# A change to a kernel

A Trainium2 kernel in raw Bass. Each change is traced through the code before it is run; then its result is given, and at the end why.

## The inputs

From the reference program:

~~~python
D_MODEL = 1024
BATCH = 1
SEQ = 512
DEPTH = 1
GLA_HEADS = 4
GLA_DK = D_MODEL // 2 // GLA_HEADS
GLA_DV = D_MODEL // GLA_HEADS
GLA_QK_W = GLA_HEADS * GLA_DK
GLA_V_W = GLA_HEADS * GLA_DV
GLA_GATE_RANK = 16
GLA_GATE_NORMALIZER = 16.0
GLA_LOG_GATE_MIN = -0.5
GLA_CHUNK = 64
SWA_HEADS = 8
SWA_KV_HEADS = 2
SWA_HEAD_DIM = 128
SWA_Q_W = SWA_HEADS * SWA_HEAD_DIM
SWA_KV_W = SWA_KV_HEADS * SWA_HEAD_DIM
SWA_WINDOW = 128
SWA_BLOCK = 128
ROPE_THETA = 10000.0
D_FF = -(-8 * D_MODEL // (3 * 256)) * 256
NORM_EPS = 1e-6
IN_SPLITS = (GLA_QK_W, GLA_QK_W, GLA_V_W, GLA_V_W, GLA_GATE_RANK, GLA_GATE_RANK,
             SWA_Q_W, SWA_KV_W, SWA_KV_W, D_MODEL, D_MODEL)
D_IN = sum(IN_SPLITS)
MEM_LEN = 256
DA_HEADS = 8
DA_HEAD_DIM = 64
DA_QK = DA_HEADS * 2 * DA_HEAD_DIM
DA_V = DA_HEADS * 2 * DA_HEAD_DIM
Q_BLOCK = 128
SSD_EXPAND = 2
SSD_INNER = SSD_EXPAND * D_MODEL
SSD_HEAD_DIM = 64
SSD_HEADS = SSD_INNER // SSD_HEAD_DIM
SSD_GROUPS = 4
SSD_STATE = 128
def setup_inputs(seed=0):
    out = dict(first_inputs(seed))
    for name, value in second_inputs(seed + 1).items():
        if name != "x":
            out[name + "_2"] = value
    return out
def setup_inputs(seed=0):
    import zlib
    import numpy as np
    out = dict(_drawn_inputs(seed))
    spreads = {}
    factors = {'gla_gate_bias_fwd': 8.0,
     'gla_gate_bias_bwd': 8.0,
     'gla_out_norm_g': 5.75,
     'swa_q_norm_g': 8.0,
     'swa_k_norm_g': 8.0,
     'swa_sinks': 8.0,
     'norm_ffn_g': 2.925,
     'ffn1_pre_g_2': 4.055,
     'ffn1_post_g_2': 5.74,
     'mix_pre_g_2': 2.84,
     'mix_post_g_2': 4.493,
     'b_gate_2': 8.0,
     'da_lambda_q1_2': 4.701,
     'da_lambda_k1_2': 8.0,
     'da_subln_g_2': 20.886,
     'ssd_conv_b_2': 4.117,
     'ssd_norm_g_2': 15.7,
     'xa_pre_g_2': 5.467,
     'xa_post_g_2': 25.931,
     'mem_norm_g_2': 3.531,
     'ffn2_pre_g_2': 40.06,
     'ffn2_post_g_2': 200.0,
     'ssd_D_2': 8.0}
    for name, (base, spread) in spreads.items():
        noise = np.random.default_rng([zlib.crc32(name.encode()), seed]).standard_normal(out[name].shape)
        drawn = base * np.exp(spread * noise) if base else spread * noise
        out[name] = __import__('jax').numpy.asarray(drawn.astype(out[name].dtype))
    for name, factor in factors.items():
        out[name] = (out[name] * factor).astype(out[name].dtype)
    return out
~~~

## The kernel

This version passes the check below. Parts that the changes do not touch are left out, as marked.

~~~python
from contextlib import ExitStack
import numpy as np
import concourse.bass as bass
from concourse import mybir
F32 = mybir.dt.float32
F32R = mybir.dt.float32r
ACT = mybir.ActivationFunctionType
ALU = mybir.AluOpType
AX = mybir.AxisListType.X
P = 128
S = 512
D = 1024
KC = D // P
EPS = 1e-6
SUBLN_EPS = 1e-5
EXP_LN_SET = "natural_log_exp_and_others"
# ... lines 17 to 22 left out
SSD_GROUPS, SSD_HEADS, SSD_P, SSD_STATE = 4, 32, 64, 128
# ... lines 24 to 27 left out
LINE = 32
def small_layout():
    cols, at = {}, 0
# ... lines 31 to 40 left out
        cols[name] = (at, n)
# ... lines 42 to 46 left out
def alloc(nc, ctx, c):
    def sb(name, shape, dt=F32):
        return ctx.enter_context(nc.sbuf_tensor(name, shape, dt))
    c.x = sb("x_res", [P, KC, S])
    c.h_hi = sb("h_hi", [P, KC, S], F32R)
    c.h_lo = sb("h_lo", [P, KC, S], F32R)
# ... lines 53 to 61 left out
    c.acc = [ctx.enter_context(nc.psum_tensor(f"acc{i}", [P, S], F32)) for i in range(2)]
    c.loaded = [ctx.enter_context(nc.semaphore(f"w_loaded{i}")) for i in range(2)]
    c.hi_done = ctx.enter_context(nc.semaphore("w_hi_done"))
    c.lo_done = ctx.enter_context(nc.semaphore("w_lo_done"))
# ... lines 66 to 71 left out
    at = SMALL[name][0] + k
# ... lines 73 to 80 left out
def stream_loads(c, sp, stream, following, after=None):
# ... lines 82 to 117 left out
def multiply_tile(c, pe, i, k0, t, parts, cols=slice(0, S), norm=None, between=None, keep=False):
    wait_bank_free(c, pe, i, t)
    first_chunk = 0
    for p, source in enumerate(parts):
        k = k0 + p
        chunks = c.stream.units[k % c.stream.n][0]
        pe.wait_ge(c.lo_done, c.unit + i * c.stream.n + k + 1)
        for j in range(chunks):
            if norm is not None:
                norm.ready(pe, first_chunk + j)
            mm = multiply_chunk(c, pe, k, t, j, source, cols, p == 0 and j == 0, p == len(parts) - 1 and j == chunks - 1)
            if j == chunks - 1 and not keep:
                mm.then_inc(c.used, 1)
            if between is not None:
                between(first_chunk + j)
        first_chunk += chunks
# ... lines 134 to 165 left out
    sb = lambda name, shape, dt=F32: ctx.enter_context(c.nc.sbuf_tensor(tag + name, shape, dt))
    ps = lambda name: ctx.enter_context(c.nc.psum_tensor(tag + name, [P, S], F32))
    sem = lambda name: ctx.enter_context(c.nc.semaphore(tag + name))
# ... lines 169 to 176 left out
    def __init__(self, c, ctx, gain, in_bank, places=None):
        sb, ps, sem = local(c, ctx)
# ... lines 179 to 183 left out
        self.places = places
        self.total, self.log_done, self.rstd_done, self.normed_done, self.hi_done = (
            sem("total"), sem("log_done"), sem("rstd_done"), sem("normed"), sem("h_hi"))
        self.lo_done = [sem("h_lo_even"), sem("h_lo_odd")]
# ... lines 188 to 226 left out
        sb, ps, sem = local(c, ctx)
        self.x, self.hi, self.lo, self.chunks = x, hi, lo, x.shape[1]
        self.hi_done, self.lo_done = sem("split_hi"), [sem("split_lo_even"), sem("split_lo_odd")]
# ... lines 230 to 243 left out
class MemoryNorm:
    def __init__(self, c, ctx, gain, source, hi, lo):
        sb, ps, sem = local(c, ctx)
        self.c, self.gain, self.source, self.hi, self.lo = c, gain, source, hi, lo
        self.mem, self.sq = sb("mem", [P, KC, MEM]), sb("mem_sq", [P, KC, MEM])
        self.rstd, self.mean = sb("mem_rstd", [P, MEM]), ps("mem_mean")
        self.loaded, self.steps, self.total, self.log_done, self.rstd_done, self.hi_done = (
            sem("mem_in"), sem("mem_steps"), sem("mem_total"), sem("mem_log"), sem("mem_rstd"), sem("mem_hi"))
    def on_sync(self, sp):
        sp.dma_start(self.mem[:], self.source).then_inc(self.loaded, 16)
    def on_gpsimd(self, pool):
        n = [0]
        def step(ins):
            n[0] += 1
            ins.then_inc(self.steps, 1)
            pool.wait_ge(self.steps, n[0])
# ... lines 260 to 282 left out
        sb, ps, sem = local(c, ctx)
# ... lines 284 to 286 left out
        self.hi_done, self.lo_done = sem("h_hi"), sem("h_lo")
# ... lines 288 to 302 left out
        at = t
# ... lines 304 to 320 left out
        self.done, self.first = done, first
# ... lines 322 to 334 left out
        sb, ps, sem = local(c, ctx)
# ... lines 336 to 457 left out
def post_norm_stage(c, y, gain, halved, store=None):
    nc = c.nc
    with ExitStack() as ctx:
        sb, ps, sem = local(c, ctx)
        rstd, part, sq = sb("rstd", [P, S]), sb("part", [P, 4, S]), sb("sq", [P, 2, S])
# ... lines 463 to 515 left out
def front_stage(c, ctx, inputs, gate_inputs, y_hi, y_lo):
    sb, ps, sem = local(c, ctx)
    x_in, small_in, ones_in, ident_in = inputs
    w_lr, up_in, keep_in, masks_in = gate_inputs
    H = GLA_HEADS
# ... lines 521 to 527 left out
    v_tok = sb("v_tok", [P, NT, 2 * P])
# ... lines 529 to 542 left out
        sem("low"), sem("lr"), sem("z"), sem("clamped"), sem("softplus"), sem("gate_scaled"), sem("cum"))
# ... lines 544 to 574 left out
    def _(pe):
        raw = [(y_hi, y_lo)]
        h = [(c.h_hi, c.h_lo)]
        def unit(i, u):
            multiply_tile(c, pe, 0, 6 * i + u, 6 * i + u, raw if i == 0 else h,
                          norm=Ready(h_lo_done, 0) if (i, u) == (1, 0) else None)
        def low():
# ... lines 582 to 698 left out
    def _(act):
# ... lines 700 to 747 left out
        def y_split(i):
# ... lines 749 to 829 left out
    def _(dve):
# ... lines 831 to 843 left out
        def norm(k):
# ... lines 845 to 886 left out
        def mask(i):
# ... lines 888 to 892 left out
        def make_states(i):
            dve.wait_ge(kv_done, i + 1)
            kv = lambda bank, half: b[bank][:, half * 2 * P:(half + 1) * 2 * P]
            steps = (((0, None, kv(2, 0)), (1, 1, kv(2, 1)), (2, 2, kv(3, 0))),
# ... lines 897 to 913 left out
        def y_split(i):
# ... lines 915 to 1009 left out
class Attention:
    def __init__(self, c, ctx, keys, maps, dv, scale, bias, turns=2, places=None):
        sb, ps, sem = local(c, ctx)
        self.c, self.keys, self.maps, self.dv, self.scale, self.bias = c, keys, maps, dv, scale, bias
        self.width = max(n for _, n in keys) * P
        self.at = []
        at = 0
# ... lines 1017 to 1022 left out
            places = ([[sb(f"s{par}_{m}", [P, at * P]) for m in range(maps)] for par in range(2)], sb("pt", [P, at, P]))
        self.s, self.pt = places
# ... lines 1025 to 1042 left out
    def score_tile(self, pe, g, j, parts):
        n, m = divmod(j, self.maps)
        first, count = self.keys[n]
# ... lines 1046 to 1091 left out
    def outputs(self, pe, g, v_tok):
        pe.wait_ge(self.pt_done, self.turns + (g + 1) * NT)
        pe.wait_ge(self.y_free, (g + 1) * self.dv)
        for e in range(self.dv):
            for n in range(NT):
                first, count = self.keys[n]
# ... lines 1098 to 1103 left out
        sb, ps, sem = local(c, ctx)
# ... lines 1105 to 1135 left out
def swa_stage(c, ctx, y_hi, y_lo, tables, y_gla, part):
    sb, ps, sem = local(c, ctx)
    bias, cos, sin, rot = sb("bias", [P, 3 * P]), sb("cos", [P, S]), sb("sin", [P, S]), sb("rot", [P, P])
    keys = swa_keys()
# ... lines 1140 to 1144 left out
    v, v_tok, sink_exp = sb("v", [P, S]), sb("v_tok", [P, NT, P]), sb("sink_exp", [P, 2, NT])
# ... lines 1146 to 1150 left out
    v_turned, v_done, sink_done, hi_done, chain, sinks_in = (
# ... lines 1152 to 1345 left out
def gated_stage(c, ctx, branches, per, prior, out_hi, out_lo, out, gate_bias=None, whole=None):
    sb, ps, sem = local(c, ctx)
    sig, total, term = sb("sig", [P, S]), sb("total", [P, 2, S]), sb("term", [P, S])
    sum_done, hi_done, lo_done, chain = sem("sum"), sem("hi"), sem("lo"), sem("vector_chain")
# ... lines 1350 to 1352 left out
    split = Split(c, ctx, *whole) if whole is not None else None
# ... lines 1354 to 1374 left out
    def _(act):
# ... lines 1376 to 1378 left out
        def body(i, last):
            for t, b, u, a in tiles():
# ... lines 1381 to 1388 left out
                if b == nb - 1 and out_hi is not None:
                    act.wait_ge(sum_done, per * i + t + 1)
                    act.activation(out_hi[:, bass.ds(per * i + t, 1), :], total[:, t % 2, :],
                                   ACT.Copy).then_inc(hi_done, 1)
        rounds_of(c, act, body)
    @block.vector
    def _(dve):
        if split is not None:
            split.on_vector(dve)
        def body(i, last):
            n = [0]
            for t, b, u, a in tiles():
# ... lines 1401 to 1406 left out
                if b == 0 and before is None:
                    dve.tensor_tensor(whole, sig[:], c.acc[1][:], ALU.mult).then_inc(c.acc_free[1], 1)
                    final = None
                else:
                    dve.tensor_tensor(term[:], sig[:], c.acc[1][:], ALU.mult).then_inc(c.acc_free[1], 1)
# ... lines 1412 to 1416 left out
                if b == nb - 1:
# ... lines 1418 to 1421 left out
                    if out_hi is not None:
                        at = bass.ds(per * i + t, 1)
                        dve.wait_ge(hi_done, per * i + t + 1)
                        dve.tensor_tensor(out_lo[:, at, :], total[:, t % 2, :], out_hi[:, at, :].bitcast(F32),
                                          ALU.subtract).then_inc(lo_done, 1)
                        dve.wait_ge(lo_done, per * i + t + 1)
        rounds_of(c, dve, body)
LAM_INIT = 0.2
GH = SSD_HEADS // SSD_GROUPS
SUM, MINUS_SUM, DT, TO_END, WHOLE = range(5)
class SsdSteps:
    def __init__(self, c, ctx, tok, scratch, w_dt, keep_in, last_in, banks, places):
        H = SSD_HEADS
        sb, ps, sem = local(c, ctx)
        self.c, self.tok, self.scratch, self.sources = c, tok, scratch, (w_dt, keep_in[0:H, :], last_in)
# ... lines 1437 to 1442 left out
        self.tables_in, self.hi_done, self.lo_done, self.projected = (
            sem("tables"), sem("hi"), sem("lo"), sem("projected"))
# ... lines 1445 to 1452 left out
    def store(self, sp):
        sp.wait_ge(self.dve_done, 9)
        sp.dma_start(self.scratch.rearrange("g j h s -> (g j h) s"), self.sums[:]).then_inc(self.stored, 16)
    def project(self, pe, between):
        pe.wait_ge(self.lo_done, 1)
# ... lines 1458 to 1465 left out
    def turn(self, pe):
        H = SSD_HEADS
# ... lines 1468 to 1472 left out
    def last_rows(self, pe):
        H = SSD_HEADS
        pe.wait_ge(self.tok_done, 1)
        pe.matmul(self.whole[:, 0:NT * H], self.last[:], self.by_tok[:], start=True, stop=True).then_inc(self.whole_done, 1)
    def split_weights(self, act):
        act.wait_ge(self.tables_in, 48)
        act.activation(self.hi[:], self.raw[:], ACT.Copy).then_inc(self.hi_done, 1)
# ... lines 1480 to 1490 left out
    def tables(self, act):
        tok, H = self.tok, SSD_HEADS
        act.preload_act_table_set(EXP_LN_SET)
        act.wait_ge(self.turn_done, 2)
        act.activation(self.by_tok[:], self.turned[0][:, 0:NT * H], ACT.Copy).then_inc(self.tok_done, 1)
        act.wait_ge(self.tok_done, 1)
        act.activation(tok[:, :, SUM], self.grouped(self.by_tok[:]), ACT.Copy).then_inc(self.tok_done, 1)
        act.activation(tok[:, :, MINUS_SUM], self.grouped(self.by_tok[:]), ACT.Copy, scale=-1.0).then_inc(self.tok_done, 1)
        act.activation(tok[:, :, DT], self.grouped(self.turned[1][:, 0:NT * H]), ACT.Copy).then_inc(self.tok_done, 1)
        act.wait_ge(self.whole_done, 1)
        act.activation(tok[:, :, WHOLE], self.grouped(self.whole[:, 0:NT * H]), ACT.Exp).then_inc(self.tok_done, 1)
        act.wait_ge(self.dve_done, 10)
        act.activation(tok[:, :, TO_END], tok[:, :, TO_END], ACT.Exp).then_inc(self.tok_done, 1)
# ... lines 1504 to 1507 left out
    def split_weights_lo(self, dve):
        dve.wait_ge(self.hi_done, 1)
        dve.tensor_tensor(self.lo[:], self.raw[:], self.hi[:].bitcast(F32), ALU.subtract).then_inc(self.lo_done, 1)
# ... lines 1511 to 1514 left out
    def steps(self, dve):
        e, u, v = self.e, self.u, self.v
        dve.wait_ge(self.act_done, 3)
        self._step(dve, dve.tensor_scalar(u, e, 1.0, None, ALU.add))
        dve.wait_ge(self.act_done, 4)
        self._step(dve, dve.scalar_tensor_tensor(e, u, -1.0, e, ALU.mult, ALU.add))
        self._step(dve, dve.reciprocal(u, u))
        self._step(dve, dve.scalar_tensor_tensor(e, e, 1.0, u, ALU.add, ALU.mult))
        self._step(dve, dve.tensor_tensor(v, v, e, ALU.add))
        self._step(dve, dve.scalar_tensor_tensor(self.dt[:], self.x, 0.0, v, ALU.max, ALU.add))
        self._step(dve, dve.tensor_scalar(u, self.dt[:], self.a_neg[:], -1.0, ALU.mult, ALU.mult))
        self._step(dve, dve.tensor_tensor_scan(self.sums[:], self.keep[:], u, 0.0, ALU.mult, ALU.add))
# ... lines 1527 to 1539 left out
def branch_stage(c, ctx, places, y_hi, y_lo, causal, gain, part, steps):
    sb, ps, sem = local(c, ctx)
    H = DA_HEADS
    mask = sb("mask", [P, S])
# ... lines 1544 to 1546 left out
    v_tok = sb("v_tok", [P, 2, NT, P])
# ... lines 1548 to 1553 left out
    v_turned, squared, total, rstd_done, y_done, hi_done, lo_done, chain, scaled, v_done = (
        sem("v_turned"), sem("squared"), sem("total"), sem("rstd"), sem("y"), sem("y_hi"), sem("y_lo"),
        sem("vector_chain"), sem("scaled"), sem("v_tok"))
    norm = Norm(c, ctx, gain, True, [att.s[1][m][:, n * S:(n + 1) * S] for m in range(2) for n in range(2)])
    steps = SsdSteps(c, ctx, *steps, (*att.score, *att.turn),
# ... lines 1559 to 1564 left out
    def _(sp):
        sp.dma_start(mask[:], causal).then_inc(tables_in, 16)
        steps.load(sp)
        n = c.stream.n
        for k in range(n):
# ... lines 1570 to 1573 left out
            sp.wait_ge(c.lo_done, c.unit + k + 1)
            load_unit(c, sp, k % 2, chunks, src(0))
        sp.wait_ge(steps.stored, 16)
# ... lines 1577 to 1647 left out
    def _(act):
        def take(g, name, to):
            k = places[name, g]
            wait_tile(c, act, 0, k)
            act.activation(to[:, g % 2, :], c.acc[k % 2][:], ACT.Copy).then_inc(c.acc_free[k % 2], 1)
        def take_v_tok(g):
            act.wait_ge(v_turned, g + 1)
            act.activation(v_tok[:, g % 2], mixed[:], ACT.Copy).then_inc(mixed_free, 1)
# ... lines 1656 to 1665 left out
        def y_split(g):
            act.wait_ge(y_done, g + 1)
            act.activation(y_hi[:, g, :], y[:], ACT.Copy).then_inc(hi_done, 1)
        def weights_hi(g, name):
            split_hi(c, act, 0, places[name, g])
        def gate(g):
# ... lines 1672 to 1675 left out
            act.activation(part[:, g, :], c.acc[k % 2][:], ACT.Sigmoid, bias=bias).then_inc(c.acc_free[k % 2], 1)
# ... lines 1677 to 1714 left out
    def _(dve):
# ... lines 1716 to 1724 left out
        dve.tensor_tensor(lam[:, 7:8], lam[:, 5:6], lam[:, 6:7], ALU.subtract).then_inc(lam_done, 1)
        dve.wait_ge(lam_done, 2)
        dve.wait_ge(tables_in, 16)
        def weights(g):
# ... lines 1729 to 1739 left out
            for n in range(NT):
                at = slice(att.at[n] * P, (att.at[n] + n + 1) * P)
                s1, s2 = (att.s[par][m][:, at] for m in range(2))
# ... lines 1743 to 1745 left out
        def normed_output(g):
            dve.wait_ge(rstd_done, g + 1)
            if g > 0:
                dve.wait_ge(lo_done, g)
# ... lines 1750 to 1753 left out
        def y_split(g):
            dve.wait_ge(hi_done, g + 1)
            dve.tensor_tensor(y_lo[:, g, :], y[:], y_hi[:, g, :].bitcast(F32), ALU.subtract).then_inc(lo_done, 1)
        def weights_lo(g, name):
            split_lo(c, dve, 0, places[name, g])
        def product(j):
# ... lines 1760 to 1762 left out
            dve.tensor_tensor(part[:, j, :], part[:, j, :], c.acc[k % 2][:], ALU.mult).then_inc(c.acc_free[k % 2], 1)
            weights_lo(j, "value")
        for g in range(H):
# ... lines 1766 to 1775 left out
            if g > 0:
                y_split(g - 1)
            if g == 4:
                steps.split_weights_lo(dve)
            weights_lo(g, "gate")
        steps.argument(dve)
        normed_output(H - 1)
        y_split(H - 1)
        for j in range(2):
            product(j)
        steps.steps(dve)
        for j in range(2, 5):
            product(j)
        steps.to_end(dve)
        for j in range(5, KC):
            product(j)
def scan_units(a):
    order = [(n, g) for g in range(SSD_GROUPS) for n in ("b", "c", *(f"{n}{j}" for j in range(GH // 2) for n in "xz"))]
    index = {"b": 0, "c": 1, **{f"x{j}": 2 + j for j in range(4)}, **{f"z{j}": 6 + j for j in range(4)}}
# ... lines 1795 to 1802 stand in the diff
    xs, zs = sb("xs", [P, 2, S]), sb("z_silu", [P, 2, S])
    b_, c_, b_tok = sb("b", [P, S]), sb("c", [P, S]), sb("b_tok", [P, NT, P])
# ... lines 1805 to 1812 stand in the diff
    b_turned, b_tok_done, cb_raw, cb_done = sem("b_turned"), sem("b_tok"), sem("cb_raw"), sem("cb")
    turned, x_dt, x_end, state_raw, states = sem("x_turned"), sem("x_dt"), sem("x_end"), sem("state_raw"), sem("states")
    cut_done, decayed, pair_decayed, weighed = sem("cut"), sem("decay"), sem("pair_decay"), sem("m")
    off_done, diag_done, moved_done, skip_done, joined, y_done = (
        sem("off"), sem("diag"), sem("moved"), sem("skip"), sem("joined"), sem("y"))
    squared, total, log_done, rstd_done, y_out_done = sem("squared"), sem("total"), sem("log"), sem("rstd"), sem("y_out")
    block = ctx.enter_context(c.nc.Block())
    at = lambda t: slice(t * P, (t + 1) * P)
# ... lines 1821 to 1823 left out
    rate = lambda i, j, kind, n: tok[:, i, kind, 0:n, 2 * j:2 * j + 2].unsqueeze(3).to_broadcast([P, n, 2, SSD_P])
    @block.sync
    def _(sp):
        def load_rows(p):
            s, (i, j) = p % 2, divmod(p, GP)
            sp.dma_start(rows[:, s], scratch[i, j].unsqueeze(0).to_broadcast([P, 2, S])).then_inc(rows_in[s], 16)
            for h in range(2):
                sp.dma_start(pair_rows[64 * h:64 * h + 64, s, :],
                             scratch[i, j, h].unsqueeze(0).to_broadcast([64, S])).then_inc(rows_in[s], 16)
        behind = {places[f"x{j + 1}", i] if j + 1 < GP else places["b", i + 1]: GP * i + j
                  for i in range(G) for j in range(GP) if GP * i + j + 2 < GP * G}
        sp.dma_start(mask[:], c.fwd_mask).then_inc(mask_in, 16)
# ... lines 1836 to 1838 left out
        for k in range(n):
            ahead, unit = (c.stream, k + 2) if k + 2 < n else (c.following, k + 2 - n)
            chunks, src = ahead.units[unit]
            sp.wait_ge(c.lo_done, c.unit + k + 1)
# ... lines 1843 to 1847 left out
    def _(pe):
# ... lines 1849 to 1899 left out
        def between(behind):
            def steps(chunk):
                for step, n in behind.get(chunk, ()):
                    step(n)
            return steps
# ... lines 1905 to 1928 left out
    def _(act):
        def take(name, i):
            n, k = CONV.index(name), places[name, i]
            wait_tile(c, act, 0, k)
            if 6 * i + n >= 2:
                act.wait_ge(convolved, 6 * i + n - 1)
            act.activation(u[:, n % 2, 3:], c.acc[k % 2][:], ACT.Copy).then_inc(taken, 1)
            act.activation(conv[:, n % 2, :], c.acc[k % 2][:], ACT.Identity, scale=small("ssd_conv_w_2", 24 * i + 18 + n),
                           bias=small("ssd_conv_b_2", 6 * i + n)).then_inc(c.acc_free[k % 2], 1)
            split_hi(c, act, 0, k)
        def silu(name, i):
            n = CONV.index(name)
            act.wait_ge(convolved, 6 * i + n + 1)
# ... lines 1942 to 1948 left out
            act.activation(to, conv[:, n % 2, :], ACT.Silu).then_inc(silued, 1)
        def z_silu(j, i):
# ... lines 1951 to 1954 left out
            act.activation(zs[:, j % 2, :], c.acc[k % 2][:], ACT.Silu).then_inc(c.acc_free[k % 2], 1)
# ... lines 1956 to 1958 left out
        def decays(p):
# ... lines 1960 to 1963 left out
            for h in range(2):
                for t in range(NT):
                    ins = act.activation(decay[:, h, at(t)], rows[:, p % 2, h, at(t)], ACT.Exp,
                                         bias=tok[:, i, MINUS_SUM, t, 2 * j + h:2 * j + h + 1])
# ... lines 1968 to 1971 left out
        def square(p):
# ... lines 1973 to 1975 left out
            act.activation(sq[:], y_out[:, p, :], ACT.Square).then_inc(squared, 1)
# ... lines 1977 to 1983 left out
        def gate(g):
# ... lines 1985 to 1987 left out
            act.activation(gates[:, g, :], c.acc[k % 2][:], ACT.Sigmoid, bias=bias).then_inc(c.acc_free[k % 2], 1)
        act.wait_ge(padded, 1)
        for i in range(G):
# ... lines 1991 to 1996 left out
            act.activation(b_tok[:], pb[:], ACT.Copy).then_inc(b_tok_done, 1)
            if i > 0:
                square(GP * i - 1)
            for j in range(GP):
# ... lines 2001 to 2004 left out
                act.preload_act_table_set(EXP_LN_SET)
# ... lines 2006 to 2014 left out
        gate(2)
        act.preload_act_table_set(EXP_LN_SET)
        root(G - 1)
# ... lines 2018 to 2023 stand in the diff
        def convolve(name, i):
            n = CONV.index(name)
            dve.wait_ge(taken, 6 * i + n + 1)
            wait_evacuated(c, dve, 0, places[name, i])
            for k in (2, 1, 0):
                ins = dve.scalar_tensor_tensor(conv[:, n % 2, :], u[:, n % 2, k:k + S], small("ssd_conv_w_2", 24 * i + 6 * k + n),
                                               conv[:, n % 2, :], ALU.mult, ALU.add)
                if k:
                    n_[0] += 1
                    ins.then_inc(chain, 1)
                    dve.wait_ge(chain, n_[0])
                else:
                    ins.then_inc(convolved, 1)
        def low(name, i):
            split_lo(c, dve, 0, places[name, i])
        def mask_cb(i):
            dve.wait_ge(cb_raw, i + 1)
            dve.tensor_tensor(cb[:], pb[:].rearrange("p (t l) -> p t l", t=NT),
                              mask[:].unsqueeze(1).to_broadcast([P, NT, P]), ALU.mult).then_inc(cb_done, 1)
        def cut(p):
            i, j = divmod(p, GP)
            dve.wait_ge(rows_in[p % 2], 48 * (p // 2 + 1))
            for h in range(2):
                by_chunk = rows[:, p % 2, h].rearrange("p (t l) -> p t l", t=NT)
                ins = dve.tensor_tensor(by_chunk, by_chunk, tok[:, i, SUM, :, 2 * j + h:2 * j + h + 1].to_broadcast([P, NT, P]), ALU.min)
# ... lines 2049 to 2068 left out
        def make_states(p):
# ... lines 2070 to 2074 left out
            for t in (1, 2):
                dve.wait_ge(states, 5 * p + (1 if t == 1 else 3))
                for h in range(2):
                    cols, r = slice(SSD_P * h, SSD_P * (h + 1)), 2 * j + h
                    dve.scalar_tensor_tensor(state[:, t, cols], state[:, t - 1, cols], tok[:, i, WHOLE, t, r:r + 1],
                                             pst[:, t * P + SSD_P * h:t * P + SSD_P * (h + 1)],
                                             ALU.mult, ALU.add).then_inc(states, 1)
        def finish(p):
# ... lines 2083 to 2090 left out
            dve.scalar_tensor_tensor(y_out[:, p, :], xs[:, j % 2, :], small("ssd_D_2", p), pd[:],
                                     ALU.mult, ALU.add).then_inc(skip_done, 1)
        def normed_output(i):
            dve.wait_ge(rstd_done, i + 1)
            dve.wait_ge(squared, GP * (i + 1))
            for p in range(GP * i, GP * (i + 1)):
                dve.scalar_tensor_tensor(y_out[:, p, :], y_out[:, p, :], small("ssd_norm_g_2", p), rstd[:],
# ... lines 2098 to 2101 left out
        for i in range(G):
            p = GP * i
            low("b", i)
            convolve("b", i)
            if i > 0:
                finish(p - 1)
# ... lines 2108 to 2115 stand in the diff
                low(f"z{j}", i)
                if j == 0:
                    mask_cb(i)
                scale_x(p + j)
# ... lines 2120 to 2123 left out
        low("gate", 0)
        finish(GP * G - 1)
        low("gate", 1)
        low("gate", 2)
        low("gate", 3)
# ... lines 2129 to 2134 stand in the diff
            pool.wait_ge(moved_done, p + 1)
            pool.wait_ge(skip_done, p + 1)
            pool.tensor_tensor(y_out[:, p, P:], y_out[:, p, P:], moved[:, P:], ALU.add).then_inc(joined, 1)
            pool.wait_ge(joined, p + 1)
# ... lines 2139 to 2156 stand in the diff
    def _(sp):
        memory.on_sync(sp)
        stream_loads(c, sp, c.stream, c.following)
# ... lines 2160 to 2178 stand in the diff
        lows(dve, 0)
        for g in range(KC):
            split_lo(c, dve, 0, 2 * g)
            wait_tile(c, dve, 0, 2 * g + 1)
            dve.tensor_tensor(gates[:, g, :], gates[:, g, :], c.acc[g % 2][:], ALU.mult).then_inc(c.acc_free[g % 2], 1)
            wait_evacuated(c, dve, 0, g)
            dve.tensor_tensor(part[:, g, :], part[:, g, :], gates[:, g, :], ALU.add).then_inc(sum_done, 1)
            split_lo(c, dve, 0, 2 * g + 1)
    @block.gpsimd
# ... lines 2188 to 2197 stand in the diff
    heads = range(1, XA_HEADS)
    order = ([("k", 0, e) for e in range(2)] + [("mo", t) for t in range(KC)] + [("v", 0, e) for e in range(2)]
             + [(n, g, e) for g in heads for n in "kv" for e in range(2)]
             + [("q", g, e) for g in range(XA_HEADS) for e in range(2)]
             + [("xo", t) for t in range(4)] + [("xo", t, n) for n in range(2) for t in range(4, KC)])
    def source(name, n, *rest):
        if name in ("mo", "xo"):
            return a["w_mix_out_2" if name == "mo" else "w_xo"][n]
        return a["w_xa"][n // 2, 6 * (n % 2) + 2 * "kvq".index(name) + rest[0]]
    return [(KC, lambda i, u=u: source(*u)) for u in order], {u: k for k, u in enumerate(order)}
def last_down_units(a, name, parts):
    order = list(range(6)) + [6, 7, 6, 7]
    return [(e - b, lambda i, t=t, b=b, e=e: a[name][t, :, b * P:e * P]) for t in order for b, e in parts]
class Squares:
    def __init__(self, c, ctx, total, firsts, cols, slots):
        sb, ps, sem = local(c, ctx)
        self.c, self.total, self.firsts, self.slots, self.cols = c, total, firsts, slots, cols
        self.sq = sb("sq", [P, 2 * S])
        self.squared, self.summed = sem("squared"), sem("summed")
    def place(self, n):
        w = self.cols[n].stop - self.cols[n].start
        at = n % self.slots[n]
        return self.sq[:, at * w:(at + 1) * w]
    def square(self, act, n, x):
        if n in self.firsts:
            act.wait_ge(self.summed, n)
            act.activation(self.total[:, self.cols[n]], x, ACT.Square).then_inc(self.summed, 1)
# ... lines 2225 to 2227 left out
    def gather(self, eng, n):
        if n in self.firsts:
            return
        eng.wait_ge(self.squared, n + 1 - sum(f <= n for f in self.firsts))
        eng.wait_ge(self.summed, n)
        at = self.total[:, self.cols[n]]
        eng.tensor_tensor(at, at, self.place(n), ALU.add).then_inc(self.summed, 1)
def tail_stage(c, streams, places, parts, at, mem_h, y, gains, out):
    s_cross, s_up, s_down = streams
# ... lines 2237 to 2245 left out
    with ExitStack() as ctx:
        sb, ps, sem = local(c, ctx)
# ... lines 2248 to 2251 left out
        heads_hi, heads_lo, keys, v_tok, v, q, s0, s1, pt = at
# ... lines 2253 to 2261 left out
        v_turned, v_done, hi_done, chain = sem("v_turned"), sem("v_tok"), sem("y_hi"), sem("vector_chain")
        mean_y, log_y, rooted_y, mean_x, log_x, rooted_x = (
            sem("mean_y"), sem("log_y"), sem("root_y"), sem("mean_x"), sem("log_x"), sem("root_x"))
        t_done, x_done, h_hi_done, h_lo_done = sem("t"), [sem("x_even"), sem("x_odd")], sem("h_hi"), sem("h_lo")
# ... lines 2266 to 2280 left out
        def part(dve, n, j):
# ... lines 2282 to 2286 left out
            cols = norm_cols[n]
# ... lines 2288 to 2290 left out
        def add(eng, n, j):
            eng.wait_ge(t_done, KC * n + j + 1)
            at = c.x[:, j, norm_cols[n]]
            eng.tensor_tensor(at, at, t_place(n, j), ALU.add).then_inc(x_done[j % 2], 1)
# ... lines 2295 to 2299 left out
        def take_lo(dve, n, j):
            dve.wait_ge(h_hi_done, KC * n + j + 1)
            dve.wait_ge(x_done[j % 2], x_count(n, j))
            gain, cols = xa_pre if n == 0 else ffn_pre, norm_cols[n]
            dve.scalar_tensor_tensor(c.h_lo[:, j, cols], c.x[:, j, cols], vec(c, gain, j),
                                     c.h_hi[:, j, cols].bitcast(F32), ALU.mult, ALU.subtract).then_inc(h_lo_done, 1)
# ... lines 2306 to 2311 left out
        def root_of_y(act, n):
# ... lines 2313 to 2315 left out
            cols = norm_cols[n]
            act.activation(root_y[:, cols], banks[n], ACT.Ln, scale=1.0 / D, bias=c.eps[:, 0:1]).then_inc(log_y, 1)
# ... lines 2318 to 2340 left out
        def _(pe):
            mem, h = [(mem_hi, mem_lo)], [(c.h_hi, c.h_lo)]
# ... lines 2343 to 2351 left out
            def memory(n, g, e, behind={}):
# ... lines 2353 to 2399 left out
            def xo_chunks(n, chunks):
                k = XO0 + n
                if chunks[0] == 0:
                    wait_bank_free(c, pe, 0, k)
                    pe.wait_ge(c.lo_done, c.unit + k + 1)
# ... lines 2405 to 2433 left out
            for n, m in ((1, 0), (0, 1), (1, 1)):
                for j in range(KC):
                    if n == 1 and m == 0 and j == 0:
                        wait_bank_free(c, pe, 0, 1)
                        pe.wait_ge(c.lo_done, c.unit + 2)
# ... lines 2439 to 2444 left out
            with pe.Fori(1, FFC) as i:
                multiply_tile(c, pe, i, 0, 0, h)
                multiply_tile(c, pe, i, 1, 1, h)
            enter(down_phase)
            per = len(parts)
            for n in range(6):
                multiply_tile(c, pe, 0, n * per, n, sources, norm=None if n else Ready(hid_lo_done, 0))
            for m in range(2):
                for n in range(2):
                    k = 6 + 2 * m + n
                    multiply_tile(c, pe, 0, k * per, k, sources, HALVES[m],
# ... lines 2456 to 2458 left out
        def _(act):
            def take(u):
# ... lines 2461 to 2463 left out
                to = keys[:, g, e, :] if n == "k" else v[:, g % 2, e, :]
                if n == "v" and g >= 2:
                    act.wait_ge(v_turned, g - 1)
                act.activation(to, c.acc[k % 2][:, 0:MEM], ACT.Copy).then_inc(c.acc_free[k % 2], 1)
            def take_v_tok(g):
                act.wait_ge(v_turned, g + 1)
                act.activation(v_tok[:, g], v_bank[:], ACT.Copy).then_inc(v_done, 1)
            def take_heads(g):
                for e in range(2):
                    act.wait_ge(att.outs, 2 + 2 * g + e + 1)
                    act.activation(heads_hi[:, 2 * g + e, :], att.out[e][:], ACT.Copy).then_inc(hi_done, 1)
            def split_merged(n):
                act.activation(heads_hi[:, n, :], y[:, n, :], ACT.Copy).then_inc(merged_hi, 1)
            def weights(u):
                split_hi(c, act, 0, places[u])
            def steps(n, first, end):
# ... lines 2480 to 2485 stand in the diff
                split_merged(n)
            take(("k", 0, 0))
            weights(("k", 0, 0))
# ... lines 2489 to 2498 left out
            order = [("v", 0, 0), ("v", 0, 1)] + [(n, g, e) for g in range(1, XA_HEADS) for n in "kv" for e in range(2)]
            for m, u in enumerate(order):
                take(u)
# ... lines 2502 to 2512 stand in the diff
                    take_heads(g - 2)
                if g > 0:
                    att.exponentials(act, g - 1, (g - 1) % 2)
# ... lines 2516 to 2528 left out
            for n in range(12):
# ... lines 2530 to 2534 left out
                if n > 8:
                    steps(1, 2 * n - 18, 2 * n - 16)
            steps(1, 6, KC)
            root_of_y(act, 2)
            steps(2, 0, KC)
# ... lines 2540 to 2547 left out
            def hid_high(i):
                act.wait_ge(hid_done, i + 1)
                act.activation(hid_hi[:, bass.ds(i, 1), :], hid[:], ACT.Copy).then_inc(hid_hi_done, 1)
# ... lines 2551 to 2569 left out
        def _(dve):
            def merged_low(n):
                dve.wait_ge(merged_hi, n + 1)
                dve.tensor_tensor(heads_lo[:, n, :], y[:, n, :], heads_hi[:, n, :].bitcast(F32),
                                  ALU.subtract).then_inc(merged_lo[n % 2], 1)
            def weights(u):
                split_lo(c, dve, 0, places[u])
            def take_q(g, e):
# ... lines 2578 to 2581 left out
                dve.tensor_tensor(q[:, g % 2, e, :], c.acc[k % 2][:], root_x[:], ALU.mult).then_inc(c.acc_free[k % 2], 1)
# ... lines 2583 to 2589 left out
            def heads_low(g):
                for e in range(2):
                    dve.wait_ge(hi_done, 2 * g + e + 1)
                    dve.tensor_tensor(heads_lo[:, 2 * g + e, :], att.out[e][:], heads_hi[:, 2 * g + e, :].bitcast(F32),
                                      ALU.subtract).then_inc(att.y_free, 1)
            def take_y(k, row, cols):
                wait_tile(c, dve, 0, k)
                dve.tensor_copy(y[:, row, cols], c.acc[k % 2][:, cols]).then_inc(c.acc_free[k % 2], 1)
            def steps(n, first, end):
                for j in range(first, end):
                    if j < KC:
                        part(dve, n, j)
                    if n > 0 and j % 2 == 0 and 0 < j <= KC:
# ... lines 2603 to 2608 stand in the diff
            dve.wait_ge(zeroed, 1)
            for n in (0, 2):
                merged_low(n)
            weights(("k", 0, 0))
# ... lines 2613 to 2616 left out
                take_y(places["mo", n], n, full)
                if n == KC - 1:
                    y_sq.gather(dve, n)
                weights(("mo", n))
# ... lines 2621 to 2628 stand in the diff
                if g > 0:
                    att.maxima(dve, g - 1, (g - 1) % 2)
                take_q(g, 0)
                weights(("q", g, 0))
# ... lines 2633 to 2641 left out
            for n in range(12):
# ... lines 2643 to 2650 left out
                if n >= 8:
                    steps(1, 2 * n - 16, 2 * n - 14)
            steps(1, 8, KC + 2)
            steps(2, 0, KC + 2)
# ... lines 2655 to 2658 left out
            def hid_low(i):
                dve.wait_ge(hid_hi_done, i + 1)
                dve.tensor_tensor(hid_lo[:, bass.ds(i, 1), :], hid[:], hid_hi[:, bass.ds(i, 1), :].bitcast(F32),
                                  ALU.subtract).then_inc(hid_lo_done, 1)
                dve.wait_ge(hid_lo_done, i + 1)
            wait_tile(c, dve, 0, 0)
            dve.tensor_copy(gate[:], c.acc[0][:]).then_inc(c.acc_free[0], 1)
            split_lo(c, dve, 0, 0)
            wait_tile(c, dve, 0, 1)
            dve.tensor_copy(up[:], c.acc[1][:]).then_inc(c.acc_free[1], 1)
# ... lines 2669 to 2677 left out
            with dve.Fori(1, FFC) as i:
                wait_tile(c, dve, i, 0)
                dve.tensor_tensor(gate[:], c.acc[0][:], root_x[:], ALU.mult).then_inc(gate_done, 1)
# ... lines 2681 to 2684 left out
                dve.tensor_tensor(up[:], c.acc[1][:], root_x[:], ALU.mult).then_inc(c.acc_free[1], 1)
# ... lines 2686 to 2691 left out
            for n in range(10):
# ... lines 2693 to 2697 left out
                row, cols = n if n < 8 else n - 2, y_cols[20 + n]
                dve.tensor_copy(y[:, row, cols], c.acc[n % 2][:, cols]).then_inc(c.acc_free[n % 2], 1)
# ... lines 2700 to 2706 left out
        def _(pool):
            for n in range(1, KC, 2):
                pool.wait_ge(merged_hi, n + 1)
                pool.tensor_tensor(heads_lo[:, n, :], y[:, n, :], heads_hi[:, n, :].bitcast(F32),
                                   ALU.subtract).then_inc(merged_lo[n % 2], 1)
# ... lines 2712 to 2749 left out
def build_program(nc, a, out):
# ... lines 2751 to 2770 left out
    units, scan_places = scan_units(a)
    s_ssd = Stream(1, units, len(units))
    s_sout = Stream(1, [(KC, lambda i, g=g, u=u: a["w_ssd_out"][g, u]) for g in range(KC) for u in (1, 2)], KC)
    units, cross_places = cross_units(a)
    s_cross = Stream(1, units, len(units))
# ... lines 2776 to 2778 left out
    def pair(ctx, name, chunks, cols=S):
        return (ctx.enter_context(nc.sbuf_tensor(name + "_hi", [P, chunks, cols], F32R)),
                ctx.enter_context(nc.sbuf_tensor(name + "_lo", [P, chunks, cols], F32R)))
    def buf(ctx, name, shape):
        return ctx.enter_context(nc.sbuf_tensor(name, shape, F32))
    def placed(name, shape, dt):
        return nc.alloc_sbuf_tensor_at(name, shape, dt, offset=PLACES[name])
    scratch = nc.dram_tensor("ssd_sums", (SSD_GROUPS, GH // 2, 2, S), F32).ap()
    c.fwd_mask = a["masks"][:, 0]
    with ExitStack() as ctx:
        alloc(nc, ctx, c)
        with ExitStack() as mix:
# ... lines 2791 to 2793 left out
            y_swa, part = pair(mix, "y_swa", KC), buf(mix, "part_gla", [P, KC, S])
            swa_stage(c, s_swa, s_mix, *y_swa, [a[n] for n in ("swa_bias", "cos", "sin", "rot")], y_gla, part)
            merged = pair(mix, "merged", KC)
            gated_stage(c, s_mix, s_out, [[y_swa]], 1, part, *merged, None)
# ... lines 2798 to 2804 left out
        part = buf(part_place, "part_attn", [P, KC, S])
        with ExitStack() as mix:
            tok = buf(mix, "tok", [P, SSD_GROUPS, 5, NT, GH])
            with ExitStack() as g:
                y_da = pair(g, "y_da", KC)
                branch_stage(c, s_da, s_ssd, branch_places, *y_da, a["causal"], "mix_pre_g_2", part,
# ... lines 2811 to 2819 stand in the diff
                ("v_tok", [P, XA_HEADS, 2, 2 * P], F32), ("v", [P, 2, 2, MEM], F32), ("q", [P, 2, 2, S], F32),
                ("s0", [P, NT * 2 * P], F32), ("s1", [P, NT * 2 * P], F32), ("pt", [P, NT * 2, P], F32))]
            tail_stage(c, (s_cross, s_gu3, s_dn3), cross_places, DOWN, at, mem_h, part,
                       ("mix_post_g_2", "xa_pre_g_2", "xa_post_g_2", "ffn2_pre_g_2", "ffn2_post_g_2"), out)
# ... lines 2824 to 2832 left out
    at, out = 0, []
# ... lines 2834 to 2838 left out
def padded(ws, first, cols=P):
    w = np.zeros((ws[0].shape[0], cols), np.float32)
    for x, f in zip(ws, first):
# ... lines 2842 to 2875 left out
        at, n = SMALL[name]
# ... lines 2877 to 2918 left out
~~~

## The check

Each version is built for the chip and then run in the instruction-level simulator with its race detector on. The run must end, and the outputs must be finite and agree with the reference within bounds. A version can fail by a data race, a semaphore race, a deadlock, NaN or inf, wrong values, a read of memory that it has not written, or a refusal by the build. The simulator fills memory that was never written with NaN and refuses most reads of bytes that still belong to an earlier tile.

## Change 1, to the kernel above

~~~diff
--- before.py
+++ after.py
@@ -1795,8 +1795,14 @@
     units = [(KC, lambda i, n=n, g=g: a["w_ssd"][g, index[n]]) for n, g in order]
     units += [(KC, lambda i, g=g: a["w_ssd_out"][g, 0]) for g in range(KC)]
     return units, {u: k for k, u in enumerate(order + [("gate", g) for g in range(KC)])}
+EARLY = 6
+HID = 110976
+EARLY_AT = 209408
+PLACES = {"y_ssd_lo": HID + 2560, "y_ssd_early": EARLY_AT, "heads_hi": HID, "heads_lo": HID + 16384, "keys": HID + 32768, "v_tok": HID + 40960, "v": HID + 49152,
+          "q": HID + 53248, "s0": HID + 61440, "s1": HID + 65536, "mem_h_hi": HID + 69632, "mem_h_lo": HID + 77824,
+          "pt": HID + 86016}
 @stage
-def scan_stage(c, ctx, places, tok, scratch, y_out, gates):
+def scan_stage(c, ctx, places, tok, scratch, y_out, gates, y_split):
     sb, ps, sem = local(c, ctx)
     GP, G = GH // 2, SSD_GROUPS
     u, conv = sb("conv_in", [P, 2, 3 + S]), sb("conv", [P, 2, S])
@@ -1805,8 +1811,10 @@
     cb, decay, m = sb("cb", [P, NT, P]), sb("decay", [P, 2, S]), sb("m", [P, 2, S])
     xdt, xend, state = sb("x_dt", [P, NT, P]), sb("x_to_end", [P, 3, P]), sb("state", [P, 3, P])
     moved, pair_decay, sq, rstd = sb("moved", [P, S]), sb("pair_decay", [P, S]), sb("sq", [P, S]), sb("rstd", [P, S])
+    mask = sb("mask", [P, P])
     rows, pair_rows = sb("rows", [P, 2, 2, S]), sb("pair_rows", [P, 2, S])
-    mask = sb("mask", [P, P])
+    y_low, early = y_split
+    early_hi, early_lo = sem("early_hi"), sem("early_lo")
     px, pst, pb, pn, pd, po = (ps(n) for n in ("px", "pst", "pb", "pn", "pd", "po"))
     mask_in, padded, rows_in = sem("mask_in"), sem("padded"), [sem("rows0"), sem("rows1")]
     taken, convolved, chain, silued, z_done = sem("taken"), sem("conv"), sem("chain"), sem("silu"), sem("z_silu")
@@ -2018,6 +2026,10 @@
         act.preload_act_table(ACT.Sigmoid)
         for g in range(3, KC):
             gate(g)
+            if g < KC - 1:
+                for p in (2 * g - 6, 2 * g - 5):
+                    if p < EARLY:
+                        act.activation(early[:, p, :], y_out[:, p, :], ACT.Copy).then_inc(early_hi, 1)
     @block.vector
     def _(dve):
         n_ = [0]
@@ -2108,8 +2120,8 @@
             low("c", i)
             convolve("c", i)
             for j in range(GP):
+                convolve(f"x{j}", i)
                 low(f"x{j}", i)
-                convolve(f"x{j}", i)
                 cut(p + j)
                 if j > 0:
                     finish(p + j - 1)
@@ -2129,6 +2141,11 @@
         normed_output(G - 1)
         for g in range(4, KC):
             low("gate", g)
+            for p in (2 * g - 8, 2 * g - 7):
+                if p < EARLY:
+                    dve.wait_ge(early_hi, p + 1)
+                    dve.tensor_tensor(y_low[:, p, :], y_out[:, p, :], early[:, p, :].bitcast(F32),
+                                      ALU.subtract).then_inc(early_lo, 1)
     @block.gpsimd
     def _(pool):
         for p in range(GP * G):
@@ -2139,18 +2156,25 @@
             pool.wait_ge(z_done, p + 1)
             pool.tensor_tensor(y_out[:, p, :], y_out[:, p, :], zs[:, p % 2, :], ALU.mult).then_inc(y_done, 1)
 @stage
-def values_stage(c, ctx, y, y_low, gates, part, memory):
-    high, low = [c.h_hi, c.h_lo], [y_low[:, n * KC:(n + 1) * KC, :] for n in range(2)]
+def values_stage(c, ctx, y, split, gates, part, memory):
+    y_low, early = split
+    low = [y_low[:, n * KC:(n + 1) * KC, :] for n in range(2)]
+    high = [c.h_hi, c.h_lo]
     memory = MemoryNorm(c, ctx, *memory)
     sb, ps, sem = local(c, ctx)
     hi_done, lo_done, sum_done = sem("y_hi"), [sem("y_lo_even"), sem("y_lo_odd")], sem("sum")
     block = ctx.enter_context(c.nc.Block())
     class Halves:
         def ready(self, pe, k):
-            pe.wait_ge(lo_done[k % 2], k // 2 + 1)
+            if k >= EARLY:
+                pe.wait_ge(lo_done[k % 2], (k - EARLY) // 2 + 1)
+    class FirstHigh:
+        def __getitem__(self, at):
+            rows, j, cols = at
+            return (early if j < EARLY else c.h_hi)[rows, j, cols]
     def lows(eng, first):
-        for k in range(first, 2 * KC, 2):
-            eng.wait_ge(hi_done, k + 1)
+        for k in range(EARLY + first, 2 * KC, 2):
+            eng.wait_ge(hi_done, k - EARLY + 1)
             eng.tensor_tensor(low[k // KC][:, k % KC, :], y[:, k, :], high[k // KC][:, k % KC, :].bitcast(F32),
                               ALU.subtract).then_inc(lo_done[k % 2], 1)
     @block.sync
@@ -2160,19 +2184,19 @@
     @block.tensor
     def _(pe):
         for g in range(KC):
-            multiply_tile(c, pe, 0, 2 * g, g, list(zip(high, low)), norm=Halves() if g == 0 else None)
-            if g == 4:
+            multiply_tile(c, pe, 0, 2 * g, g, list(zip([FirstHigh(), c.h_lo], low)), norm=Halves() if g == 0 else None)
+            if g == 2:
                 memory.on_tensor(pe)
     @block.scalar
     def _(act):
-        act.preload_act_table_set(EXP_LN_SET)
-        for k in range(2 * KC):
+        for k in range(EARLY, 2 * KC):
             act.activation(high[k // KC][:, k % KC, :], y[:, k, :], ACT.Copy).then_inc(hi_done, 1)
         for k in range(2 * KC):
             split_hi(c, act, 0, k)
-            if k == 10:
+            if k == 6:
+                act.preload_act_table_set(EXP_LN_SET)
                 memory.roots(act)
-            if k == 14:
+            if k == 11:
                 memory.take_hi(act)
     @block.vector
     def _(dve):
@@ -2188,10 +2212,6 @@
     def _(pool):
         lows(pool, 1)
         memory.on_gpsimd(pool)
-HID = 110976
-PLACES = {"y_ssd_lo": HID + 2560, "heads_hi": HID, "heads_lo": HID + 16384, "keys": HID + 32768, "v_tok": HID + 40960, "v": HID + 49152,
-          "q": HID + 53248, "s0": HID + 61440, "s1": HID + 65536, "mem_h_hi": HID + 69632, "mem_h_lo": HID + 77824,
-          "pt": HID + 86016}
 HALF = S // 2
 HALVES = [slice(n * HALF, (n + 1) * HALF) for n in range(2)]
 def cross_units(a):
@@ -2480,6 +2500,7 @@
                 for j in range(first, end):
                     take_hi(act, n, j)
                     square_x(act, n, j)
+            HIGH = [2, 3] + [4 + 2 * j for j in range(1, KC - 2)]
             enter(cross)
             act.preload_act_table_set(EXP_LN_SET)
             for n in range(4):
@@ -2502,11 +2523,12 @@
                 weights(u)
                 if m == 0:
                     root_of_y(act, 0)
-                if 2 <= m < 2 + KC:
-                    steps(0, m - 2, m - 1)
+                if m in HIGH:
+                    steps(0, HIGH.index(m), HIGH.index(m) + 1)
                 if u[0] == "k" and u[2] == 0:
                     take_v_tok(u[1] - 1)
             take_v_tok(XA_HEADS - 1)
+            steps(0, KC - 1, KC)
             root_of_x(act, 0)
             for g in range(XA_HEADS):
                 if g > 1:
@@ -2603,6 +2625,11 @@
                         add(dve, n, j - 1)
                     if n < 3 and j >= 2:
                         take_lo(dve, n, j - 2)
+            BESIDE = {1: [(part, 0)], 2: [(part, 1)]}
+            for j in range(KC - 2):
+                BESIDE[3 + 2 * j] = [(take_lo, j)]
+                BESIDE[4 + 2 * j] = [(part, j + 2)]
+            BESIDE[13] += [BESIDE.pop(14)[0]]
             enter(cross)
             att.start_dve(dve)
             dve.memset(zero[:], 0.0).then_inc(zeroed, 1)
@@ -2621,8 +2648,10 @@
             order = [("v", 0, 0), ("v", 0, 1)] + [(n, g, e) for g in range(1, XA_HEADS) for n in "kv" for e in range(2)]
             for m, u in enumerate(order):
                 weights(u)
-                if 1 <= m < 1 + KC + 2:
-                    steps(0, m - 1, m)
+                for step, j in BESIDE.get(m, ()):
+                    step(dve, 0, j)
+            for j in (KC - 2, KC - 1):
+                take_lo(dve, 0, j)
             for g in range(XA_HEADS):
                 if g > 1:
                     heads_low(g - 2)
@@ -2811,9 +2840,10 @@
                              (tok, scratch, a["w_dt"], a["keep"], a["last"]))
             with ExitStack() as ssd:
                 y_ssd, gates = buf(ssd, "y_ssd", [P, 2 * KC, S]), buf(ssd, "gates", [P, KC, S])
-                scan_stage(c, s_ssd, s_sout, scan_places, tok, scratch, y_ssd, gates)
+                y_split = (placed("y_ssd_lo", [P, 2 * KC, S], F32R), placed("y_ssd_early", [P, EARLY, S], F32R))
+                scan_stage(c, s_ssd, s_sout, scan_places, tok, scratch, y_ssd, gates, y_split)
                 mem_h = [placed(n, [P, KC, MEM], F32R) for n in ("mem_h_hi", "mem_h_lo")]
-                values_stage(c, s_sout, s_cross, y_ssd, placed("y_ssd_lo", [P, 2 * KC, S], F32R), gates, part, ("mem_norm_g_2", a["mem"], *mem_h))
+                values_stage(c, s_sout, s_cross, y_ssd, y_split, gates, part, ("mem_norm_g_2", a["mem"], *mem_h))
         with part_place:
             at = [placed(n, shape, dt) for n, shape, dt in (
                 ("heads_hi", [P, KC, S], F32R), ("heads_lo", [P, KC, S], F32R), ("keys", [P, XA_HEADS, 2, MEM], F32),
~~~

### Trace

1. The diff, hunk by hunk.
 - Constants: `EARLY = 6`, `EARLY_AT = 209408`, `PLACES` moved up, with `y_ssd_early` added.
 - Scan allocations: `mask` is now before `rows`, `pair_rows`; `y_split` is a new argument; new semaphores `early_hi`, `early_lo`.
 - Scan ACT: copies `y_out` rows 0 to 5 into `early` after gates 3 to 5.
 - Scan DVE: `convolve` of x now precedes `low`; `y_low` rows 0 to 5 are written after `low("gate", 4..6)`.
 - Values stage: loops start at `EARLY`; `FirstHigh`; the memory norm's steps come earlier (g 2, k 6, k 11).
 - Tail ACT: `HIGH` picks when `steps(0, ...)` runs, plus `steps(0, KC - 1, KC)`.
 - Tail DVE: the `BESIDE` table, plus `take_lo` for j = 6 and 7 after the loop.
 - `build_program`: passes `y_split` to both stages.

2. Where does `early` lie? Its size is 6·512·4 = 12288 bytes, so it covers 209408 to 221696. With `tok` (2560 bytes) at `HID`, `y_ssd` starts at 113536, `gates` at 146304, and the scan's local buffers at 162688. Counting them with `conv_in` (4120 bytes) padded to 4128: conv, xs, zs 12288; b, c, b_tok 6144; cb, decay, m 10240; x_dt, x_to_end, state 5120; moved, pair_decay, sq, rstd 8192; mask 512. The sum is 46624, so `rows` starts at 209312. `rows` (8192) and `pair_rows` (4096) are together as long as `early` and start 96 bytes below it, so `early` lies over them but for its last 96 bytes. The top is unchanged, since `mask` only changed places. The layout is inferred from sizes.

3. Is `early` written while `rows` is still live? The last users are `cut(15)` on DVE and the decay steps on ACT. `root(G - 1)` follows them on ACT and rests on the last pairs' squares, which come from y after the decays. The copies sit after `gate(3)`, later still. In the values stage the memory norm's local buffers end near 180096 and `mem_h_lo` ends at 196992, so `early` stays intact until PE reads it.

4. `y_ssd_lo` at `HID + 2560` = 113536 is `y_ssd` itself, so the subtraction works in place. Are rows 0 to 5 final when ACT copies them? ACT passes `gate(3)` only after PE's tile, whose weights need DVE's `split_lo`. The printed tail of DVE has `normed_output(G - 1)` alone after `low("gate", 3)`, so groups 0 and 1 are normalized in the left-out loop lines before it. The Trainium skill's PSUM page calls VectorE's queue strict FIFO, and `cut` already leans on one increment for two instructions. The in-place write waits on `early_hi` at p+1: p = 0 and 1 follow `low("gate", 4)` and need 1 and 2, posted after `gate(3)`; p = 4 and 5 follow `low("gate", 6)` and need 5 and 6, posted after `gate(5)`. No cycle shows, because ACT's gate(g-1) needs only earlier `low` calls.

5. `convolve` ahead of `low` for x: `convolve` waits on `taken` and on ACT's evacuation, both posted in `take` without needing this `low`. Unit k's tile is awaited before `split_hi(k)`, so that split serves a later unit, and delaying its `lo` only delays PE.

6. Values stage counts. `hi_done` counts from k = 6: k = 6 needs 1, k = 15 needs 10. `lo_done[0]` gets k = 6, 8, ..., 14, with thresholds 1 to 5; `lo_done[1]` gets 7, ..., 15, likewise 1 to 5. `FirstHigh` returns `early` for j below 6 and `c.h_hi` for rows 6 and 7, which ACT writes. `memory.on_tensor` comes after tile 2 (units 4 and 5) and the roots after `split_hi(6)`; `take_hi` at 11 depends on pool steps fed by those roots. The preload now stands directly before the roots, and the copies before it use a function that the ScalarE page says is in every set. This closes on the printed lines.

7. Tail ACT, how many trips? `keys` occupies 40960 - 32768 = 8192 bytes at 2·256·4 = 2048 per head, so `XA_HEADS` is 4. `order` has 2 + 3·2·2 = 14 entries, so m runs 0 to 13. With KC = 8, `HIGH = [2, 3] + [4 + 2 * j for j in range(1, 6)]` is [2, 3, 6, 8, 10, 12, 14].

8. Trips by hand: m = 2 runs j = 0, m = 3 runs j = 1, m = 6 runs j = 2, m = 8 runs j = 3, m = 10 runs j = 4, m = 12 runs j = 5. The entry 14 stands for j = 6, and m never reaches 14. After the loop comes `steps(0, KC - 1, KC)`, which is j = 7 alone. Is j = 6 done elsewhere on ACT? The printed lines from the loop through `root_of_x(act, 0)` are complete there, and later `steps` calls have n = 1 or 2. So `take_hi(act, 0, 6)` and `square_x(act, 0, 6)` never happen.

9. DVE against that. `BESIDE` holds odd keys 3 to 13 for `take_lo` 0 to 5 and even keys 4 to 14 for `part` 2 to 7; `BESIDE[13] += [BESIDE.pop(14)[0]]` folds the out-of-range entry into trip 13. DVE's table covers all its parts; the ACT list has no such fold. After the loop DVE runs `take_lo(dve, 0, 6)` and `take_lo(dve, 0, 7)`, with `dve.wait_ge(h_hi_done, KC * n + j + 1)`: 7 and then 8.

10. One increment per `take_hi` matches those waits, so ACT supplies 6 in the loop and at most one more for j = 7: total 7. The wait for 7 can pass, with row 6 of `c.h_hi` still left from the values stage, but the wait for 8 cannot pass until ACT reaches `steps(1, ...)`. ACT first goes through `att.exponentials`, which need scores from the q that DVE makes in `take_q`, after the blocked `take_lo`. Neither moves. The missing square of chunk 6 also leaves the x sum short: `gather` waits for `squared` counts that include it, so `root_of_x` may stop ACT sooner. Both paths end in a hang.

11. Weighing. The scan and values changes close on their counts. The missing chunk 6 is fixed by Python list lengths, so it holds on every schedule. Whatever stale row 6 would do to the values, the run cannot finish to show it. The forecast is a deadlock in the tail stage, with DVE at `h_hi_done` 8 and ACT waiting on work behind it.

Verdict before the run: it deadlocks (chance of passing: 3 in 100).

### Result

The version deadlocked.

~~~text
DeadlockException: Deadlock detected!
simulate(): machine quiescent with 17 timeline(s) still parked — deadlock:
  Core 0: PE waits for PL, PL waits for ACT, ACT waits for PE.
  The program has branches, so an instruction said to be still to come may never run.
  Core 0: PE is stuck at I-14305 (Matmult, kernel.py:2343): 19_summed (Sem176) is 7 and must be >= 8. PL I-17236 (TensorTensor, kernel.py:2254) would add 1, but comes 1 instruction after I-17235, where PL is stuck; 16 more instructions would add to it.
  Core 0: PL is stuck at I-17235 (EventSemaphore, just before kernel.py:2254): 19_squared (Sem177) is 6 and must be >= 7. ACT I-16320 (Activation, kernel.py:2247) would add 1, but comes 110 instructions after I-16135, where ACT is stuck; 13 more instructions would add to it.
  Core 0: ACT is stuck at I-16135 (Activation, kernel.py:2346): 16_mean_x (Sem164
~~~

## Trying a fix

Step 8 found it: `steps` skips chunk 6 on ACT. Five loop squares after the first plus chunk 7's give PL's `squared` 6 of 7, so PE's `summed` stays 7 of 8; ACT's line is cut at `mean_x`. The post-loop call must supply both chunks, before `root_of_x`.

~~~diff
--- before.py
+++ after.py
@@ -2529,5 +2529,5 @@
                     take_v_tok(u[1] - 1)
             take_v_tok(XA_HEADS - 1)
-            steps(0, KC - 1, KC)
+            steps(0, KC - 2, KC)
             root_of_x(act, 0)
             for g in range(XA_HEADS):
~~~

ACT now posts eight `h_hi_done` increments and seven `squared` ones, which covers PL's wait for 7 and DVE's waits for 7 and 8. DVE runs `part` for chunks 6 and 7 in trips 12 and 13, before its own late `take_lo` calls, so no new cycle shows. No buffer changes size. The remaining risk is a race or cycle in left-out tail lines, or wrong values from the early split that the hang hid; a pass is likely. Chance of passing: 88 in 100.

The patched version passed the check.

The patch cures the fault: the check passes with chunk 6 issued. The patched version was not run on a chip. Chunk 6's high half and square come after the loop, not in it as the entry 14 meant, and `HIGH` keeps that dead entry. "The post-loop call must supply both chunks" is too strong: reachable entries in `HIGH` could supply chunk 6. The count of `h_hi_done` rests on the left-out body of `take_hi`.

## Why change 1 failed

The deciding rule is the code's own wait counts: each waited count must be reached by increments that do not themselves come behind that wait. Before the change, `if 2 <= m < 2 + KC` used trips 2 to 9, all inside the 14 of the loop, so every chunk ran. A chip would hang as well: the Trainium skill's page on debugging hangs lists unsatisfiable semaphore waits as a cause.

The trace in hindsight. The forecast of a deadlock was right, and step 8 decided it.

Step 10's main path is not what happened: "ACT first goes through `att.exponentials`". ACT stopped before that call, waiting on `mean_x`, in a cycle with PE and Pool. Step 10 named this only as a side path. Step 11's "DVE at `h_hi_done` 8 and ACT waiting on work behind it" is likewise not the reported cycle; whether DVE was parked there is not shown.

Step 2's padding of `conv_in` to 4128 bytes is a guess, and steps 3 and 4 rest partly on left-out lines. The pass of the patched version shows no race there, but it does not settle those readings.

To carry over. When a schedule of steps is recast as a list of loop indices, list its values, check each against the loop's last index, and confirm that every step number is issued, counting the calls after the loop.
